# A change to a kernel

A Trainium2 kernel in raw Bass. Each change is traced through the code before it is run; then its result is given, and at the end why.

## The inputs

From the reference program:

~~~python
D_MODEL = 1024
BATCH = 1
SEQ = 512
DEPTH = 2
MLA_HEADS = 8
MLA_NOPE = 64
MLA_ROPE = 32
MLA_V = 64
MLA_Q_RANK = 768
MLA_KV_RANK = 256
DSA_HEADS = 4
DSA_DIM = 64
IDX_HEADS = 8
IDX_DIM = 32
DSA_TOPK_MAX = 256
RET_HEADS = 4
RET_DK = 64
RET_DV = 64
RET_CHUNK = 128
D_FF = 4 * D_MODEL
ROPE_THETA = 10000.0
EPS = 1e-6
Q_BLOCK = 128
MIX_WIDTH = MLA_HEADS * MLA_V + DSA_HEADS * DSA_DIM + RET_HEADS * RET_DV
MLA_COLS = (MLA_Q_RANK, MLA_KV_RANK, MLA_ROPE)
DSA_COLS = (DSA_HEADS * DSA_DIM, DSA_DIM, DSA_DIM, IDX_HEADS * IDX_DIM, IDX_DIM, IDX_HEADS)
RET_COLS = (RET_HEADS * RET_DK, RET_HEADS * RET_DK, RET_HEADS * RET_DV, RET_HEADS * RET_DV)
SPLITS = MLA_COLS + DSA_COLS + RET_COLS
IN_WIDTH = sum(SPLITS)
HEAD_DIM = 64
N_GDN = 6
N_NSA = 6
N_NSA_KV = 2
NSA_REP = N_NSA // N_NSA_KV
N_SB = 4
D_GDN = N_GDN * HEAD_DIM
D_NSA = N_NSA * HEAD_DIM
D_NSA_KV = N_NSA_KV * HEAD_DIM
D_SB = N_SB * HEAD_DIM
D_MIX = D_GDN + D_NSA + D_SB
GDN_CONV = 4
GDN_CHUNK = 64
def setup_inputs(seed=0):
    out = dict(first_inputs(seed))
    for name, value in second_inputs(seed + 1).items():
        if name != "x":
            out[name + "_2"] = value
    return out
def setup_inputs(seed=0):
    import zlib
    import numpy as np
    out = dict(_drawn_inputs(seed))
    spreads = {}
    factors = {'g_q': 6.91,
     'ln_mix_2': 4.99,
     'gdn_norm_2': 25.567,
     'nsa_pe_k_2': 8.0,
     'nsa_norm_2': 64.0,
     'sb_norm_2': 64.0,
     'ln_ffn_2': 7.472,
     'ln_ple_2': 64.0,
     'ple_norm_2': 185.747,
     'ln_final_2': 169.628,
     'nsa_pe_v_2': 8.0}
    for name, (base, spread) in spreads.items():
        noise = np.random.default_rng([zlib.crc32(name.encode()), seed]).standard_normal(out[name].shape)
        drawn = base * np.exp(spread * noise) if base else spread * noise
        out[name] = jnp.asarray(drawn.astype(out[name].dtype))
    for name, factor in factors.items():
        out[name] = (out[name] * factor).astype(out[name].dtype)
    return out
~~~

## The kernel

This version passes the check below. Parts that the changes do not touch are left out, as marked.

~~~python
import math
from contextlib import ExitStack, contextmanager
import numpy as np
import concourse.bass as bass
from concourse import mybir
from concourse.alu_op_type import AluOpType as ALU
F32 = mybir.dt.float32
F32R = mybir.dt.float32r
I32 = mybir.dt.int32
ACT = mybir.ActivationFunctionType
AX = mybir.AxisListType
P = 128
SEQ = 512
TT = SEQ // P
# ... lines 15 to 42 left out
HD = 64
GDN_H, NSA_H, NSA_G, SB_H = 6, 6, 2, 4
# ... lines 45 to 48 left out
N_CMP = (SEQ - CMP_LEN) // CMP_STRIDE + 1
# ... lines 50 to 108 left out
        self.ps = ctx.enter_context(nc.psum_tensor("ps", [P, 8, BANK], F32))
        self.x = self.sb("x", [P, TT, DM])
        self.x_ssq = self.sb("x_ssq", [P, TT])
        self.block, self.now, self.signals, self.sync_before, self.end = None, [], {}, {}, None
# ... lines 113 to 118 left out
    def tile(self, name, shape, dt=F32, **where):
        return self.nc.sbuf_tensor(name + self.tag, shape, dt, **where)
# ... lines 121 to 147 left out
        at = {}
# ... lines 149 to 153 left out
    def load_up_to(self, sp, end, first=0, slot_read=None):
        end = min(end, self.may_load)
# ... lines 156 to 171 left out
class SplitWeights:
# ... lines 173 to 183 left out
    def part(self, j, half, k):
        w = self.plan[j][3]
        return self.buf[:, j % 2, half, k * w:(k + 1) * w]
    def make_hi(self, act, j):
# ... lines 188 to 192 left out
        src, g, row = self.c.chunk(self.first + j), self.gain.get(j), self.plan[j][0]
        for k in range(self.plan[j][1]):
            if g is None:
                self.c.nc.scalar.copy(self.part(j, 0, k), src[:, k, :]).then_inc(self.hi_made, 1)
# ... lines 197 to 199 left out
    def make_lo(self, dve, j):
        if not j < self.n:
            return
        src, g, row = self.c.chunk(self.first + j), self.gain.get(j), self.plan[j][0]
        for k in range(self.plan[j][1]):
# ... lines 205 to 208 left out
            else:
                self.c.nc.vector.scalar_tensor_tensor(
                    out=self.part(j, 1, k), in0=src[:, k, :], scalar=g[:, row + k:row + k + 1],
                    in1=self.part(j, 0, k).bitcast(F32), op0=ALU.mult, op1=ALU.subtract).then_inc(self.lo_made, 1)
# ... lines 213 to 220 left out
    nc.tensor.matmul(bank, sh, mh, start=start, stop=False)
    nc.tensor.matmul(bank, sh, ml, start=False, stop=False)
    return nc.tensor.matmul(bank, sl, mh, start=False, stop=stop)
def norm_transpose(c, name, src, groups, gain, half, hl, load=None):
    nc = c.nc
    G = len(groups)
# ... lines 227 to 282 left out
def gemm_tokens(c, name, aT, k_tiles, n_chunks, out, add=None, k0=0):
    nc = c.nc
    deep = [q[1][1] for q in c.queue[c.used:]]
    cols, at = [], 0
# ... lines 287 to 295 left out
    with ExitStack() as ctx, c.stage(name, "hi", "lo", "filled", "act_kept", "dve_kept") as (
# ... lines 297 to 324 left out
        def keep(engine, n, scalar):
            _, _, n0, width = w.plan[cols[n][0]]
            for t in range(TT):
# ... lines 328 to 334 left out
                if scalar:
                    nc.scalar.copy(out(t, n0, width), bank).then_inc(act_kept, 1)
# ... lines 337 to 367 left out
        r, to = slice(HD * (f % 2), HD * (f % 2 + 1)), slice(HD * (1 - f % 2), HD * (2 - f % 2))
        self.nc.vector.tensor_tensor(self.qhl[to, f // 2, f % 2, :], self.qT[r, f // 2, :],
                                     self.qhl[r, f // 2, f % 2, :].bitcast(F32), ALU.subtract).then_inc(done, 1)
def transpose_tiles(c, name, jobs, also_pool=None, also_act=None, first_dve=None, wait_source=None, by_dve=None,
# ... lines 372 to 378 left out
    def halves(i, dst):
# ... lines 380 to 383 left out
    with c.stage(name, "turned", "act_kept", "dve_kept", "made", "acted", goes_on=goes_on) as (
# ... lines 385 to 389 left out
        def kept(engine, i):
            if i in by_dve:
                engine.wait_ge(dve_kept, by_dve.index(i) + 1)
            else:
                engine.wait_ge(act_kept, by_act.index(i) + 1)
# ... lines 395 to 433 left out
        def _(dve):
            if first_dve is not None:
                first_dve(dve, made)
            for i, (src, m, dst, scale) in enumerate(jobs):
                if i in split:
                    dve.wait_ge(act_kept, by_act.index(i) + 1)
# ... lines 440 to 449 left out
def transpose_split(c, name, src, hl, n):
    nc = c.nc
    with c.stage(name, "turned", "his") as (block, turned, his):
# ... lines 453 to 459 left out
        def _(act):
            for k in range(n):
                act.wait_ge(turned, k + 1)
                nc.scalar.copy(hl[:, 0, k, :], c.banks(k)).then_inc(his, 1)
# ... lines 464 to 468 left out
def relu_squared_gemm(c, name, hl, F, u):
    nc = c.nc
    per_chunk, deep = 4, DM // P // 4
    with ExitStack() as ctx:
        r = ctx.enter_context(c.tile(name + "r", [P, 4, SEQ], F32))
        y = ctx.enter_context(c.tile(name + "y", [P, 4, SEQ], F32))
        with c.stage(name, "hi", "lo", "filled", "relu_done", "squared", "his", "los") as (
# ... lines 476 to 501 left out
            def _(act):
                made = 0
                for g in range(F // per_chunk):
# ... lines 505 to 507 left out
                    for b in range(per_chunk):
# ... lines 509 to 516 left out
                        if f:
                            act.wait_ge(squared, f)
                            nc.scalar.copy(u[:, 0, f - 1, :], y[:, (f - 1) % 4, :]).then_inc(his, 1)
                act.wait_ge(squared, F)
                nc.scalar.copy(u[:, 0, F - 1, :], y[:, (F - 1) % 4, :]).then_inc(his, 1)
# ... lines 522 to 543 left out
class TokenSplit:
    def __init__(self, c, hl, src, turned, his, los):
        self.c, self.hl, self.src = c, hl, src
# ... lines 547 to 553 left out
    def views(self, t, b):
        bank = self.c.banks(2 * t + b).rearrange("p (k n) -> p k n", n=P)
        part = lambda half: self.hl[:, half, 4 * b:4 * b + 4, t * P:(t + 1) * P]
        return bank, part(0), part(1)
    def high(self, act, t):
        for b in range(2):
            bank, hi, _ = self.views(t, b)
            act.wait_ge(self.turned, 2 * t + b + 1)
            self.c.nc.scalar.copy(hi, bank).then_inc(self.his, 1)
# ... lines 563 to 572 left out
    def __init__(self, c, w, parts, aT, k0, x, split, sems, free, ready, scaled=None):
        self.c, self.w, self.parts, self.aT, self.k0, self.x, self.split = c, w, parts, aT, k0, x, split
        self.filled, self.added, self.squares, self.meaned, self.rooted, self.rows = sems
        self.free, self.ready = free, ready
        self.k_tiles = sum(w.plan[j][1] for j in parts[0])
        self.ssq, self.rstd, self.junk, self.xn, self.half = scaled or (None,) * 5
# ... lines 579 to 608 left out
        dst = self.x[:, t, n0:n0 + width]
# ... lines 610 to 635 left out
        front, back = self.parts[1]
# ... lines 637 to 722 left out
        for i, (half, t) in enumerate(pairs_of_tiles(0, 1)):
# ... lines 724 to 733 left out
    def __init__(self, c, ssq, rstd, half, junk, sems, order=(0, 1, 2, 3)):
        self.c, self.ssq, self.rstd, self.half, self.junk, self.order = c, ssq, rstd, half, junk, order
# ... lines 736 to 757 left out
class Projection:
    def __init__(self, c, w, cols, aT, out, sems, free, ready, rstd=None, bank=None, act_tiles=(0, 2)):
        self.c, self.w, self.cols, self.aT, self.out, self.rstd = c, w, cols, aT, out, rstd
        self.bank = bank or (lambda n, t: (n % 2) * TT + t)
        self.filled, self.act_kept, self.dve_kept = sems
        self.free, self.ready = free, ready
# ... lines 764 to 784 left out
    def wait_kept(self, pe, n, t):
        if t in self.act_tiles:
            pe.wait_ge(self.act_kept, len(self.act_tiles) * n + self.act_tiles.index(t) + 1)
        else:
            pe.wait_ge(self.dve_kept, len(self.dve_tiles) * n + self.dve_tiles.index(t) + 1)
# ... lines 790 to 833 left out
class IndexSearch:
# ... lines 835 to 840 left out
    def tile(self, t):
        return self.score[:, SCORE_AT[t]:SCORE_AT[t] + (t + 1) * P]
# ... lines 843 to 860 left out
    def keep_queries(self, act, banks):
        act.wait_ge(self.turned, 1)
        self.c.nc.scalar.copy(self.qiT[:, 0, :], self.c.banks(banks[0]))
        self.c.nc.scalar.copy(self.qiT[:, 1, :], self.c.banks(banks[1])).then_inc(self.act_kept, 1)
# ... lines 865 to 1200 left out
class DeltaGates:
    def __init__(self, c, zab, rows, half, qkv, g, a, e, ea, norm, sq, sems):
        self.c, self.zab, self.rows, self.half, self.qkv, self.g = c, zab, rows, half, qkv, g
# ... lines 1204 to 1206 left out
        W = GDN_H * HD
# ... lines 1208 to 1269 left out
    def total(self, dve, t):
        dve.wait_ge(self.squared, t + 1)
        self.c.nc.vector.tensor_reduce(self.norm[:, t, :], self.sq[:, t % 2, :].rearrange("p (h d) -> p h d", d=HD),
                                       AX.X, ALU.add).then_inc(self.summed, 1)
# ... lines 1274 to 1280 left out
    def scale(self, dve):
        nc, H = self.c.nc, GDN_H
# ... lines 1283 to 1288 left out
        nc.vector.tensor_tensor(self.q4, self.q4, wide(self.norm[:, :, 0:H]), ALU.mult).then_inc(self.normed, 1)
        nc.vector.tensor_tensor(self.k4, self.k4, wide(self.norm[:, :, H:]), ALU.mult).then_inc(self.normed, 1)
        nc.vector.tensor_tensor(self.v4, self.v4, wide(self.g["beta"]), ALU.mult).then_inc(self.normed, 1)
def projections_b(c, hl, cols, rows, half, proj, zab, qkv, g, sT, scratch, cos, sin, pos_i, small_loads, end):
# ... lines 1293 to 1302 left out
    with ExitStack() as ctx:
# ... lines 1304 to 1309 left out
        with c.stage("bin", "hi", "lo", "final_meaned", "final_rooted", "final_rows",
# ... lines 1311 to 1401 left out
            def keep_turned_act(act, f):
                act.wait_ge(c_turned, f + 1)
                nc.scalar.copy(*turned_view(f)).then_inc(c_act, 1)
# ... lines 1405 to 1697 left out
class ReluSquared:
    def __init__(self, c, w, j0, i, F, hl, u, r, y, sems, free):
        self.c, self.w, self.j0, self.base, self.F, self.hl = c, w, j0, i * F, F, hl
        self.u, self.r, self.y, self.free, self.n_group = u, r, y, free, i * F // 4
# ... lines 1702 to 1723 left out
    def high(self, act, f):
        act.wait_ge(self.squared, self.base + f + 1)
        self.c.nc.scalar.copy(self.u[:, 0, f, :], self.y[:, f % 4, :]).then_inc(self.his, 1)
# ... lines 1727 to 1842 left out
class ConvGate:
    def __init__(self, c, w, j0, i, F, hl, weight, u, acc, silus, sems, free):
        self.c, self.w, self.j0, self.i, self.F, self.hl, self.weight = c, w, j0, i, F, hl, weight
        self.u, self.acc, self.silus, self.free = u, acc, silus, free
# ... lines 1847 to 1880 left out
        cw, a, bank = self.weight(f), self.acc[:, (self.all + f) % 4, :], self.c.banks(f % 8)
# ... lines 1882 to 1902 left out
    def high(self, act, m):
        act.wait_ge(self.timed, self.base + m + 1)
        self.c.nc.scalar.copy(self.u[:, 0, m, :], self.silus[:, m, :]).then_inc(self.his, 1)
# ... lines 1906 to 1935 left out
class LayerTail:
# ... lines 1937 to 1940 left out
        self.ssq, self.rstd, self.junk, self.half, self.row, self.row_dram = ssq, rstd, junk, half, row, row_dram
# ... lines 1942 to 1951 left out
    def high_p(self, act):
        for k in range(2):
            act.wait_ge(self.p_turned, k + 1)
            self.c.nc.scalar.copy(self.pT[:, 0, k, :], self.c.banks(k)).then_inc(self.p_his, 1)
# ... lines 1956 to 2267 left out
def softmax_attention(c, name, heads, meanwhile=None, beside=None, ready=None, guest=None,
# ... lines 2269 to 2272 left out
    with ExitStack() as ctx:
# ... lines 2274 to 2281 left out
        with c.stage(name, "scores", "maxed", "probs", "turned", "probsT", "outs", "kept", "step", "pool_step",
# ... lines 2283 to 2340 left out
            def _(dve):
                step = Steps(dve, step_sem)
                for i in range(U + 5):
                    if i < U:
# ... lines 2345 to 2350 left out
                        nc.vector.tensor_reduce(negmax[:, i % 8:i % 8 + 1], c.ps[:, i % NS, 0:nk],
                                                AX.X, ALU.max, negate=True).then_inc(maxed, 1)
# ... lines 2353 to 2371 left out
            def _(act):
                for i in range(U + 3):
# ... lines 2374 to 2387 left out
                    if 0 <= u < U:
# ... lines 2389 to 2392 left out
                        nc.scalar.copy(pT[:, u % 2, 0:nk], c.ps[:, 4 + u % 2, 0:nk]).then_inc(probsT, 1)
def retention(c, name, qT, kT, v, decay, out, gate, g_ret, var, beside, queries,
# ... lines 2395 to 2397 left out
    with c.stage(name, "dots", "inners", "outs", "kept", "step", "squares", "q_his", "q_los", "sums", "gated",
# ... lines 2399 to 2435 left out
        def _(dve):
# ... lines 2437 to 2448 left out
            for h in range(RET_H):
                dve.wait_ge(squares, h + 1)
                nc.vector.tensor_reduce(var[:, :, h], sq[:, h], AX.X, ALU.add).then_inc(sums, 1)
# ... lines 2452 to 2459 left out
        def _(act):
# ... lines 2461 to 2466 left out
            for h in range(RET_H):
# ... lines 2468 to 2470 left out
                nc.scalar.copy(out[:, :, h, :], o).then_inc(kept, 1)
    return kept, q_his, q_los, sums, gated
def group_norm(nc, pool, step, out, gate, sums, half):
    shape = [P, TT, RET_H, HD]
    wide = lambda r: r.unsqueeze(3).broadcast_to(shape)
    step(nc.gpsimd.tensor_scalar(sums, sums, 1.0 / HD, EPS, ALU.mult, ALU.add))
    step(nc.gpsimd.tensor_tensor(sums, sums, half[:, 0:1].unsqueeze(2).broadcast_to([P, TT, RET_H]), ALU.pow))
    step(nc.gpsimd.tensor_tensor(out, out, wide(sums), ALU.mult))
    step(nc.gpsimd.tensor_tensor(out, out, gate, ALU.mult))
def head_norm(c, name, src, heads, gain, dst, half, center=False, gate=None, scratch=None):
    nc = c.nc
    shape = [P, TT, heads, HD]
    with ExitStack() as ctx:
# ... lines 2484 to 2486 left out
        with c.stage(name, "summed", "power", "rstd", "step") as (
                block, summed, power, rstd, step_sem):
            @block.gpsimd
            def _(pool):
# ... lines 2491 to 2493 left out
                nc.gpsimd.tensor_tensor(
                    ssq, ssq, half[:, 0:1].unsqueeze(2).broadcast_to([P, TT, heads]),
                    ALU.pow).then_inc(rstd, 1)
            @block.vector
            def _(dve):
                step = Steps(dve, step_sem)
                z = src
                if center:
                    step(nc.vector.tensor_reduce(mean[:], src, AX.X, ALU.add))
                    step(nc.vector.tensor_scalar(mean[:], mean[:], -1.0 / HD, None, ALU.mult))
                    step(nc.vector.tensor_tensor(y, src, mean[:].unsqueeze(3).broadcast_to(shape), ALU.add))
                    z = y
                step(nc.vector.tensor_tensor(sq, z, z, ALU.mult))
                nc.vector.tensor_reduce(ssq, sq, AX.X, ALU.add).then_inc(summed, 1)
# ... lines 2508 to 2514 left out
                nc.vector.tensor_tensor(dst, sq, ssq.unsqueeze(3).broadcast_to(shape), ALU.mult)
class RotationTables:
# ... lines 2517 to 2522 left out
    def vector(self, dve):
# ... lines 2524 to 2536 left out
        step(nc.vector.tensor_tensor(ang[:], pos[:].unsqueeze(2).broadcast_to(shape),
                                     self.inv.unsqueeze(1).broadcast_to(shape), ALU.mult))
# ... lines 2539 to 2541 left out
        for part in (c1, c2, c3, c4):
            step(nc.vector.scalar_tensor_tensor(out=ang[:], in0=k[:], scalar=-part, in1=ang[:],
# ... lines 2544 to 2553 left out
def conv_gemm(c, name, hl, widths, taps, weight, acc, silu_out, times=None):
# ... lines 2555 to 2558 left out
    blocks = sum(sizes)
    F, u = times or (blocks, None)
    with ExitStack() as ctx, c.stage(name, "hi", "lo", "filled", "convolved", "silus", "step", "timed",
# ... lines 2562 to 2568 left out
        def _(pe):
            for g, size in enumerate(sizes):
                if starts[g] + size > 8:
                    pe.wait_ge(convolved, starts[g] + size - 8)
                for j in range(g * deep, (g + 1) * deep):
                    row, kt = w.plan[j][0:2]
                    for b in range(size):
                        for k in range(kt):
                            if b == 0:
                                w.wait_tile(pe, j, k)
                            s = slice(b * P, (b + 1) * P)
                            ins = product(nc, c.banks((starts[g] + b) % 8),
                                          (w.part(j, 0, k)[:, s], w.part(j, 1, k)[:, s]),
# ... lines 2582 to 2585 left out
                        elif row + kt == 8:
                            ins.then_inc(filled, 1)
        @block.vector
        def _(dve):
# ... lines 2590 to 2595 left out
            for g, size in enumerate(sizes):
# ... lines 2597 to 2619 left out
            for m in range(max(0, blocks - F - 2), blocks - F):
                low(m)
        @block.scalar
        def _(act):
            def high(m):
                if m >= 0:
                    act.wait_ge(timed, m + 1)
                    nc.scalar.copy(u[:, 0, m, :], silu_out(m)).then_inc(his, 1)
            made = 0
            for g, size in enumerate(sizes):
# ... lines 2630 to 2638 left out
            if F < blocks:
                high(blocks - F - 1)
        if F < blocks:
            @block.gpsimd
            def _(pool):
                pool.wait_ge(silus, F)
                for f in range(F, blocks):
# ... lines 2646 to 2651 left out
    end = c.end
# ... lines 2653 to 2691 left out
class HeadNorm:
    def __init__(self, nc, src, gain, half, sq, ssq, sems):
        self.nc, self.src, self.gain, self.half, self.sq, self.ssq = nc, src, gain, half, sq, ssq
# ... lines 2695 to 2698 left out
    def total(self, dve):
        dve.wait_ge(self.squared, 1)
        self.nc.vector.tensor_reduce(self.ssq, self.sq, AX.X, ALU.add).then_inc(self.summed, 1)
# ... lines 2702 to 2705 left out
    def root(self, pool):
# ... lines 2707 to 2709 left out
        self.nc.gpsimd.tensor_tensor(self.ssq, self.ssq, self.half[:, 0:1].unsqueeze(2).broadcast_to(self.shape[0:3]),
                                     ALU.pow).then_inc(self.powered, 1)
    def scale(self, dve):
        dve.wait_ge(self.powered, 2)
        dve.wait_ge(self.squared, 1 + TT)
        self.nc.vector.tensor_tensor(self.src, self.src, self.ssq.unsqueeze(3).broadcast_to(self.shape), ALU.mult)
def delta_inverse(c, name, g, kT, kbT, qT, LT, attnT, dec, X, XT, whole, Y, M, norm_of, z4, z_gain, fade_keys):
    nc = c.nc
    H = GDN_H
    sizes = [2, 4, 8, 16, 32, 64]
    units = [(s, h) for s in sizes for h in range(H)]
    U, both = len(units), len(units) - H
    sl = [slice(t * P, (t + 1) * P) for t in range(TT)]
    four = lambda m: m.unsqueeze(1).broadcast_to([P, TT, P])
    by4 = lambda a: a.rearrange("p (t n) -> p t n", t=TT)
    W = TT * HD
    low, high = slice(0, HD), slice(HD, P)
# ... lines 2727 to 2732 stand in the diff
                 "powered") as (
            block, rows, row_masked, decays, dots, decayed, LT_made, cleared, cut, started, turned, X_kept, Ys, Y_kept,
            Zs, masked, XT_grown, M_turned, X_grown, *norm_sems):
        norm = norm_of(norm_sems)
# ... lines 2737 to 2745 stand in the diff
                if h >= 2:
                    pe.wait_ge(X_kept, h - 1)
                turn(6 + h % 2, XT[:, h, :]).then_inc(turned, 1)
            for h in range(H):
                b, pair = HD * (h % 2), h // 2
                if h >= 2:
                    pe.wait_ge(decays, h - 1)
                for t in range(TT):
                    ins = nc.tensor.matmul(c.ps[:, h % 2, sl[t]], g["gcum"][:, t, h:h + 1].broadcast_to([P, P]),
                                           c.ident, start=True, stop=True)
                ins.then_inc(rows, 1)
                if h >= 2:
                    pe.wait_ge(LT_made, h - 1)
                for bank, rhs in ((2, kbT), (4, qT)):
                    for t in range(TT):
                        ins = nc.tensor.matmul(c.ps[:, bank + h % 2, sl[t]], kT[b:b + HD, pair, sl[t]],
                                               rhs[b:b + HD, pair, sl[t]], start=True, stop=True)
                ins.then_inc(dots, 1)
                if h >= 3:
                    turn_start(h - 3)
            for h in range(H - 3, H):
                turn_start(h)
            for i in range(U + 4):
                if i < U:
                    s, h = units[i]
                    if i < H:
                        pe.wait_ge(X_kept, i + 1)
                    else:
                        pe.wait_ge(X_grown, i - H + 1)
                    if i >= 2:
                        pe.wait_ge(Y_kept, i - 1)
# ... lines 2777 to 2790 stand in the diff
                    s, h = units[u]
                    pe.wait_ge(Y_kept, u + 1)
                    if u >= 2:
# ... lines 2794 to 2807 stand in the diff
                    pe.wait_ge(masked, m + 1)
                    if m >= 2:
                        pe.wait_ge(X_grown, m - 1)
                    turn(4 + m % 2, M[:, m % 8, :]).then_inc(M_turned, 1)
        @block.scalar
        def _(act):
            def keep_start(h):
                act.wait_ge(turned, h + 1)
                nc.scalar.copy(X[:, h, :], c.ps[:, 6 + h % 2, 0:W]).then_inc(X_kept, 1)
            for h in range(H):
                act.wait_ge(row_masked, h + 1)
                if h >= 2:
                    act.wait_ge(decayed, h - 1)
                for t in range(TT):
                    ins = nc.scalar.activation(dec[:, h % 2, sl[t]], c.ps[:, h % 2, sl[t]], ACT.Exp,
                                               bias=g["minus_g"][:, t, h:h + 1])
                ins.then_inc(decays, 1)
                if h >= 3:
                    keep_start(h - 3)
            for h in range(H - 3, H):
                keep_start(h)
            for i, (s, h) in enumerate(units):
# ... lines 2830 to 2841 stand in the diff
                dve.wait_ge(rows, h + 1)
                r = by4(c.banks(h % 2))
                nc.vector.tensor_tensor(r, r, four(c.cst("inclT")), ALU.add).then_inc(row_masked, 1)
            mask_rows(0)
            for h in range(H):
                if h + 1 < H:
                    mask_rows(h + 1)
                dve.wait_ge(decays, h + 1)
                dve.wait_ge(dots, h + 1)
                d = dec[:, h % 2, :]
# ... lines 2852 to 2860 stand in the diff
                    s, h = units[i]
                    dve.wait_ge(Zs, i + 1)
                    if s == HD:
                        nc.vector.tensor_scalar(whole4[low, h, :, high], by4(c.ps[low, 2 + i % 2, 0:W]), -1.0, None,
                                                ALU.mult).then_inc(masked, 1)
                    else:
                        if i >= 8:
                            dve.wait_ge(XT_grown, i - 7)
                            dve.wait_ge(M_turned, i - 7)
                        nc.vector.tensor_tensor(by4(M[:, i % 8, :]), by4(c.ps[:, 2 + i % 2, 0:W]),
                                                c.cst(f"high{s}").unsqueeze(1).broadcast_to([P, TT, HD]), ALU.mult
                                                ).then_inc(masked, 1)
                m = i - 2
                if 0 <= m < both:
                    h = units[m][1]
                    dve.wait_ge(M_turned, m + 1)
                    if m < H:
                        dve.wait_ge(X_kept, m + 1)
                    else:
                        dve.wait_ge(X_grown, m - H + 1)
                    nc.vector.tensor_tensor(X[:, h, :], X[:, h, :], c.ps[:, 4 + m % 2, 0:W], ALU.add
# ... lines 2882 to 2891 left out
        def _(pool):
            nc.gpsimd.memset(whole4[high, :, :, low], 0.0).then_inc(cleared, 1)
# ... lines 2894 to 2896 left out
            for h in range(H):
                xt = by4(XT[:, h, :])
                pool.wait_ge(cut, h + 1)
                nc.gpsimd.tensor_tensor(xt, xt, c.cst("ident64").unsqueeze(1).broadcast_to([P, TT, HD]), ALU.add
# ... lines 2901 to 2903 left out
            for i, (s, h) in enumerate(units):
                if i == 14:
                    norm.root(pool)
                if 20 <= i < 20 + TT:
                    t = i - 20
                    nc.gpsimd.tensor_tensor(z4[:, t], z4[:, t], z_gain.broadcast_to([P, H, HD]), ALU.mult)
                if s == HD:
                    continue
                pool.wait_ge(masked, i + 1)
                if i >= H:
                    pool.wait_ge(XT_grown, i - H + 1)
                else:
                    pool.wait_ge(started, i + 1)
                nc.gpsimd.tensor_tensor(XT[:, h, :], XT[:, h, :], M[:, i % 8, :], ALU.add).then_inc(XT_grown, 1)
def delta_scan(c, name, g, XT, attnT, qeT, vb, minus_wT, vn, out, z4, half):
    nc = c.nc
    H = GDN_H
    A = H // 2
    sl = [slice(t * P, (t + 1) * P) for t in range(TT)]
    own = lambda h: slice(h * HD, (h + 1) * HD)
    two = lambda pair: slice(pair * P, (pair + 1) * P)
    halves = [(slice(b * HD, (b + 1) * HD), b) for b in range(2)]
    with ExitStack() as ctx:
        sb = lambda n, s: ctx.enter_context(c.tile(name + n, s, F32))
        S, faded = sb("S", [P, 2, A, P]), sb("faded", [P, A, HD])
        sq, ssq = sb("sq", [P, 2, H, HD]), sb("ssq", [P, TT, H])
        with c.stage(name, "ws", "ws_kept", "news", "news_kept", "outs", "outs_kept", "grown", "states", "cleared",
# ... lines 2931 to 2934 left out
            def _(pe):
                for pair in range(A):
                    for h in (2 * pair, 2 * pair + 1):
                        b = HD * (h % 2)
                        for t in range(TT):
                            ins = nc.tensor.matmul(c.ps[b:b + HD, pair, sl[t]], g["kbe"][:, t, own(h)],
                                                   XT[:, h, sl[t]], start=True, stop=True)
                    ins.then_inc(ws, 1)
                for t in range(TT):
# ... lines 2944 to 2948 left out
                    for pair in range(A):
# ... lines 2950 to 2952 left out
                        for h in (2 * pair, 2 * pair + 1):
                            ins = nc.tensor.matmul(c.ps[:, new, own(h)], XT[:, h, sl[t]], vb[:, t, own(h)],
# ... lines 2955 to 2959 left out
                    if t < TT - 1:
                        for h in range(H):
# ... lines 2962 to 2976 left out
            def _(act):
# ... lines 2978 to 2980 left out
                for t in range(TT):
                    o = c.ps[:, (4, 7)[t % 2], 0:H * HD].rearrange("p (h d) -> p h d", d=HD)
# ... lines 2983 to 2986 left out
                    nc.scalar.copy(out[:, t], o).then_inc(outs_kept, 1)
            def wide(t):
                return ssq[:, t, :].unsqueeze(2).broadcast_to([P, H, HD])
            @block.gpsimd
            def _(pool):
                nc.gpsimd.memset(S[:], 0.0).then_inc(cleared, 1)
                for t in range(TT):
# ... lines 2994 to 2997 left out
                    nc.gpsimd.tensor_tensor(ssq[:, t, :], ssq[:, t, :], half[:, 0:H], ALU.pow).then_inc(powered, 1)
# ... lines 2999 to 3005 left out
            def _(dve):
                by_pair = g["etot"].rearrange("p t (a b) -> p t a b", b=2)
                def total(t):
                    dve.wait_ge(squared, t + 1)
                    nc.vector.tensor_reduce(ssq[:, t, :], sq[:, t % 2], AX.X, ALU.add).then_inc(summed, 1)
                dve.wait_ge(cleared, 1)
                for t in range(TT):
# ... lines 3013 to 3015 left out
                    nc.vector.tensor_copy(vn[:, t % 2, :], c.ps[:, (3, 6)[t % 2], 0:H * HD]).then_inc(news_kept, 1)
# ... lines 3017 to 3027 left out
                    if t >= 1:
                        for r, b in halves:
                            ins = nc.vector.tensor_tensor(
                                faded[r], S[r, t % 2, :, r], by_pair[r, t, :, b].unsqueeze(2).broadcast_to([HD, A, HD]),
# ... lines 3032 to 3037 left out
                    for r, b in halves:
# ... lines 3039 to 3045 left out
class CompressedTail:
# ... lines 3047 to 3049 left out
    def __init__(self, c, tiles, work, queries, gates, out, score_at, sems, wait_kept):
# ... lines 3051 to 3053 left out
        (self.scores, self.step_sem, self.centred, self.exps, self.masked, self.p_turned, self.p_kept, self.outs,
# ... lines 3055 to 3071 left out
    def tensor(self, pe, i):
        c, nc = self.c, self.c.nc
        for a, at in enumerate(self.turned_at):
            if i == at:
                pe.wait_ge(self.masked, 1)
                if a:
                    pe.wait_ge(self.outs_kept, a)
                for t in range(TT):
                    ins = nc.tensor.transpose(c.ps[0:2 * NW, self.BANK, t * P:(t + 1) * P],
                                              self.s[:, a, t].rearrange("p b n -> p (b n)"), c.ident)
# ... lines 3082 to 3090 left out
    def scalar(self, act, i):
        nc = self.c.nc
        if i in self.HIGH_AT:
            self.queries.high(act, 2 + self.HIGH_AT.index(i)).then_inc(self.q_his, 1)
# ... lines 3095 to 3097 left out
        for a, at in enumerate(self.turned_at):
            if i == at:
                act.wait_ge(self.p_turned, a + 1)
                nc.scalar.copy(self.pT[:, a, :], self.c.ps[0:2 * NW, self.BANK, :]).then_inc(self.p_kept, 1)
# ... lines 3102 to 3104 left out
    def by_tile(self, m):
        return m.rearrange("p (t n) -> p t n", n=N_CMP).unsqueeze(2).broadcast_to([P, TT, 2, N_CMP])
    def vector(self, dve, i):
# ... lines 3108 to 3113 left out
        if i in self.LOW_AT:
            self.query_low(dve, 2 + self.LOW_AT.index(i))
        if i == self.ADD_AT:
            dve.wait_ge(self.scores, 1)
            dve.wait_ge(self.padded, 3)
            for a in range(NSA_H // 2):
                bank, at = self.score_at(a)
                ins = nc.vector.tensor_tensor(
                    self.s[:, a, :, :, 0:N_CMP], c.ps[:, bank, at:at + TT * 2 * NW].rearrange(
                        "p (t b n) -> p t b n", t=TT, b=2)[:, :, :, 0:N_CMP], self.by_tile(c.cst("cmp_neg")), ALU.add)
            step(ins)
        if i == self.LEAST_AT:
            step(nc.vector.tensor_reduce(self.each, self.flat, AX.X, ALU.max))
            nc.vector.tensor_tensor(self.flat, self.flat, self.each.unsqueeze(2).broadcast_to(wide),
                                    ALU.subtract).then_inc(self.centred, 1)
        if i == self.SEEN_AT:
            dve.wait_ge(self.exps, 1)
            for a in range(NSA_H // 2):
                ins = nc.vector.tensor_tensor(self.s[:, a, :, :, 0:N_CMP], self.s[:, a, :, :, 0:N_CMP],
                                              self.by_tile(c.cst("cmp_seen")), ALU.mult)
            ins.then_inc(self.masked, 1)
        if i == self.SUM_AT:
            dve.wait_ge(self.masked, 1)
            step(nc.vector.tensor_reduce(self.each, self.flat, AX.X, ALU.add))
# ... lines 3138 to 3142 left out
        for a, at in enumerate(self.turned_at):
            if i == at + 3:
                dve.wait_ge(self.outs, a + 1)
                nc.vector.tensor_tensor(self.out[:, :, 2 * a:2 * a + 2, :], c.banks(self.BANK).rearrange(
                    "p (t b d) -> p t b d", t=TT, b=2), self.st[:, a].unsqueeze(3).broadcast_to([P, TT, 2, HD]),
                                        ALU.mult).then_inc(self.outs_kept, 1)
                dve.wait_ge(self.outs_kept, a + 1)
def turned_and_compressed(c, name, turns, pads, w2, pe_tiles, kv2T, qT, queries, gates, out, mask_product, ctx):
# ... lines 3151 to 3154 left out
    H, G, N = NSA_H, NSA_G, N_CMP
# ... lines 3156 to 3159 left out
    A = H // 2
# ... lines 3161 to 3168 left out
    with c.stage(name, "turned", "act_kept", "dve_kept", "pe_here", "biased", "silus", "small", "small_kept",
                 "scores", "step", "centred", "exps", "masked", "p_turned", "p_kept", "outs", "outs_kept", "padded", "q_his", "q_los",
                 goes_on=True) as (
            block, turned, act_kept, dve_kept, pe_here, biased, silus, small, small_kept, scores, step_sem, centred,
            exps, masked, p_turned, p_kept, outs, outs_kept, padded, q_his, q_los):
        def wait_kept(engine, i):
            if i in by_dve:
                engine.wait_ge(dve_kept, by_dve.index(i) + 1)
            else:
                engine.wait_ge(act_kept, by_act.index(i) + 1)
        work = kv2T[:].rearrange("p i g n -> p (i g n)")
        tail = CompressedTail(c, (s[:], st[:], pT, vc),
# ... lines 3181 to 3183 left out
                              (scores, step_sem, centred, exps, masked, p_turned, p_kept, outs, outs_kept, padded,
                               q_his, q_los, pe_here, small_kept), wait_kept)
        def own_half(f):
            return slice(HD * (f % 2), HD * (f % 2 + 1))
        def halves(i):
# ... lines 3189 to 3194 left out
        def _(pool):
            for at, pad in enumerate([kc[:], vc[:], s[:]] + pads):
                if at:
                    pool.wait_ge(padded, at)
                nc.gpsimd.memset(pad, 0.0).then_inc(padded, 1)
        @block.sync
        def _(sp):
            c.load_up_to(sp, first + 2 + RING, first, lambda sp, i: sp.wait_ge(c.chunk_used, i + 1))
        @block.tensor
        def _(pe):
            def turn(i):
                src = turns[i][0]
                if i >= 4:
                    wait_kept(pe, i - 4)
                for t in range(TT):
# ... lines 3210 to 3219 stand in the diff
                wt = c.chunk(first + i)
                pe.wait_ge(pe_here, 1)
                wait_kept(pe, 2 * i)
                wait_kept(pe, 2 * i + 1)
                for m in range(CMP_LEN // 2):
                    o, r = m // 8, 2 * (m % 8)
                    ins = nc.tensor.matmul(hid_ps[i], wt[:, m, :], windows[i][:, :, o:o + NB, r],
                                           start=(m == 0), stop=(m == CMP_LEN // 2 - 1))
                ins.then_inc(c.chunk_used, 1)
            for i in range(7):
                turn(i)
            hidden(0)
            turn(7)
# ... lines 3233 to 3261 left out
        def _(act):
            def keep(i):
                act.wait_ge(turned, i + 1)
                if i in split:
                    ins = nc.scalar.copy(turns[i][1].hi, c.ps[:, i % 4, :])
                else:
                    for dst, src in halves(i):
# ... lines 3269 to 3272 left out
            def silu(i):
                act.wait_ge(c.chunk_used, first + i + 1)
                nc.scalar.copy(bias[:, i:i + 1], hid_ps[i][:, 0, NB - 1:NB]).then_inc(biased, 1)
# ... lines 3276 to 3294 left out
        def _(dve):
            def keep(i):
                dve.wait_ge(turned, i + 1)
                if i in split:
                    dve.wait_ge(act_kept, by_act.index(i) + 1)
# ... lines 3300 to 3304 left out
                else:
                    for dst, src in halves(i):
# ... lines 3307 to 3313 left out
            for a, b in zip(mask_product, (c.ident, c.causal)):
# ... lines 3315 to 3318 left out
            def spread(dst, src):
                for at, group in dst:
                    n = at.shape[1]
                    ins = nc.vector.tensor_copy(at, src[:, group].unsqueeze(1).broadcast_to(
# ... lines 3323 to 3327 left out
            for b in range(2):
                r, ones = slice(HD * b, HD * (b + 1)), group_of(b).index(1)
# ... lines 3330 to 3336 left out
            for b in range(2):
                r, ones = slice(NW * b, NW * b + N), group_of(b).index(1)
# ... lines 3339 to 3346 left out
def stick_breaking(c, name, qT, kT, v, out, other):
# ... lines 3348 to 3350 left out
    with ExitStack() as ctx:
# ... lines 3352 to 3356 left out
        xo, gain, half = other
# ... lines 3358 to 3360 left out
        with c.stage(name, "squared", "summed", "powered", "hidden", "dots", "masked", "act_step", "logs", "softs", "suffix", "sums", "joined", "weights",
                     "outs", "kept") as (block, squared, summed, powered, hidden, dots, masked, act_step, logs, softs, suffix, sums, joined,
                                         weights, outs, kept):
            @block.tensor
            def _(pe):
                for i in range(U + 8):
                    if i < U:
                        h, j = units[i]
                        b, pair = HD * (h % 2), h // 2
                        if i >= 4:
                            pe.wait_ge(masked, i - 3)
# ... lines 3372 to 3376 left out
                    if 0 <= u < U:
# ... lines 3378 to 3382 left out
                        ins = nc.tensor.matmul(bank, c.cst("minus_from"), sp_[:, h % 2, j, 0:SEQ - j * P],
                                               start=True, stop=(j == TT - 1))
                        if j < TT - 1:
# ... lines 3386 to 3390 left out
                            ins = nc.tensor.matmul(bank[:, P:], c.cst("minus_ones"), later, start=False, stop=True)
# ... lines 3392 to 3412 left out
            def _(act):
                nc.scalar.preload_act_table_set("natural_log_exp_and_others")
                for i in range(U + 3):
                    if i < U:
# ... lines 3417 to 3419 left out
                        act.wait_ge(masked, i + 1)
# ... lines 3421 to 3436 left out
            def _(dve):
                nc.vector.tensor_copy(hide[:, 0:P], c.cst("strictT")).then_inc(hidden, 1)
                nc.vector.memset(hide[:, P:], 0.0).then_inc(hidden, 1)
                dve.wait_ge(hidden, 2)
                for i in range(U + 3):
                    if i < U:
# ... lines 3443 to 3446 left out
                        nc.vector.tensor_tensor(z[:, i % 3, 0:w], c.ps[:, i % 4, 0:w], hide[:, 0:w],
                                                ALU.add).then_inc(masked, 1)
# ... lines 3449 to 3467 left out
                    if 4 <= i < 4 + TT:
                        t = i - 4
                        dve.wait_ge(squared, t + 1)
                        nc.vector.tensor_reduce(ssq[:, t], sq[:, t], AX.X, ALU.add).then_inc(summed, 1)
                    if 8 <= i < 8 + TT:
                        t = i - 8
                        dve.wait_ge(squared, TT)
                        nc.vector.tensor_tensor(xo[:, t], xo[:, t], gain.unsqueeze(1).broadcast_to(shape[0:1] + shape[2:]),
                                                ALU.mult).then_inc(squared, 1)
                    if 13 <= i < 13 + TT:
# ... lines 3478 to 3480 left out
                        nc.vector.tensor_tensor(xo[:, t], xo[:, t], ssq[:, t].unsqueeze(2).broadcast_to(
# ... lines 3482 to 3492 left out
            def _(pool):
                for h in range(SB_H):
                    if h == 2:
# ... lines 3496 to 3498 left out
                        nc.gpsimd.tensor_tensor(ssq[:], ssq[:], half[:, 0:1].unsqueeze(2).broadcast_to(shape[0:3]),
# ... lines 3500 to 3517 left out
    for dim in (32, 64):
# ... lines 3519 to 3546 left out
        where, at = {}, 0
# ... lines 3548 to 3552 left out
def first_block(c, d, cst, layers=DEPTH):
# ... lines 3554 to 3558 left out
    half = cst("half")
# ... lines 3560 to 3578 left out
def first_layer(c, gains, g_ret, tables, decay, half, first_loads, late_load, last):
# ... lines 3580 to 3582 left out
    end = c.end
    right = ExitStack() if end is None else end.right
    hl = split_tile(right) if end is None else end.hl
    with ExitStack() as ctx2:
# ... lines 3587 to 3592 left out
        with ExitStack() as ctx3:
# ... lines 3594 to 3614 left out
            def centre_values(dve, done, i):
                rv = heads(A_RV, RET_H, RET_D)
                if i == 8:
                    nc.vector.tensor_reduce(vsum[:], rv, AX.X, ALU.add).then_inc(done, 1)
# ... lines 3619 to 3690 left out
    at, where = 0, {}
# ... lines 3692 to 3699 left out
def second_block(c, d, cst, pos_i, layers=DEPTH):
    c.cst, c.tag = cst, ""
    half = cst("half")
# ... lines 3703 to 3721 left out
    end = c.end
# ... lines 3723 to 3805 left out
def gated_delta(c, mix, zab, qkv, g, rows, half):
    nc = c.nc
    W = GDN_H * HD
# ... lines 3809 to 3811 left out
    with ExitStack() as ctx:
# ... lines 3813 to 3821 left out
        for src, dst in ((qkv[:, :, W:2 * W], kT), (qkv[:, :, 0:W], qT), (g["kb"], kbT), (g["qe"], qeT)):
# ... lines 3823 to 3837 left out
        LT, attnT, XT = (work[:, 6 * i:6 * i + 6, :] for i in (0, 1, 3))
# ... lines 3839 to 3844 left out
        with ExitStack() as ctx1:
            sb1 = lambda n, s: ctx1.enter_context(c.tile("b_" + n, s, F32))
            sq, ssq = sb1("sbsq", [P, TT, SB_H, HD])[:], sb1("sbssq", [P, TT, SB_H])[:]
            delta_inverse(c, "dinv", g, kT, kbT, qT, LT, attnT, dec, half_X, half_XT, XT,
                          packed(hT[:, 0:2, :], 4), packed(hT[:, 2:6, :], 8),
                          lambda sems: HeadNorm(nc, out_s, rows["sb_norm"].unsqueeze(1), half, sq, ssq, sems), z4,
# ... lines 3851 to 3853 left out
def program(nc, d, out):
# ... lines 3855 to 3857 left out
    with ctx:
        c = Core(nc, ctx)
        pos = c.sb("pos_i", [P, TT], I32)
        for which, where in (("a", where_a), ("b", where_b)):
            with nc.sbuf_tensor("const_" + which, [P, width(where)], F32) as ct:
                cst = lambda n, ct=ct, where=where: ct[:, where[n][0]:where[n][1]]
# ... lines 3864 to 3938 left out
~~~

## The check

Each version is built for the chip and then run in the instruction-level simulator with its race detector on. The run must end, and the outputs must be finite and agree with the reference within bounds. A version can fail by a data race, a semaphore race, a deadlock, NaN or inf, wrong values, a read of memory that it has not written, or a refusal by the build. The simulator fills memory that was never written with NaN and refuses most reads of bytes that still belong to an earlier tile. The race detector takes semaphore waits and drains, with what follows from them, as order. Queue order serves between TensorE's matmuls and transposes, except in the row-tile case below; on another engine it does not order a compute instruction's write after an earlier compute instruction's read, whatever the distance. It also counts as data races, when nothing orders them, two engines on one PSUM bank and 32-partition quadrant, reads included; two matmuls from different row tiles of one tiling mode into one bank and quadrant; and two Pool instructions in which different Q7 cores both read or both write the same 16 partitions, the cores being counted from each operand's start partition. A wait on an engine's compute instruction covers its earlier compute instructions. Most reads of SBUF or PSUM bytes last written under another tensor's name are refused, padding included.

## Change 1, to the kernel above

~~~diff
--- before.py
+++ after.py
@@ -2727,6 +2727,9 @@
     halves = (low, high)
     ps = lambda bank, t, r: c.ps[r, bank, t * HD:(t + 1) * HD]
     tile = lambda a, t, r: a[r, t * HD:(t + 1) * HD]
+    swapped = lambda t, r: (2 * (t // 2) + halves.index(r), halves[t % 2])
+    blocks = [(t + b, halves[(b + d) % 2]) for t in range(0, TT, 2) for d in range(2) for b in range(2)]
+    two_by_two = lambda a: a.rearrange("p (t b n) -> p t b n", b=2, n=HD)
     LT4, whole4 = (a.rearrange("p h (t n) -> p h t n", t=TT) for a in (LT, whole))
     with c.stage(name, "rows", "row_masked", "decays", "dots", "decayed", "LT_made", "cleared", "cut", "started", "turned",
                  "X_kept", "Ys", "Y_kept", "Zs", "masked", "XT_grown", "M_turned", "X_grown", "squared", "summed",
@@ -2737,9 +2740,8 @@
         @block.tensor
         def _(pe):
             def turn(bank, src):
-                for t in range(TT):
-                    for r in halves:
-                        ins = nc.tensor.matmul(ps(bank, t, r), tile(src, t, r), c.ident[r, r], start=True, stop=True)
+                for a in range(0, W, P):
+                    ins = nc.tensor.transpose(c.ps[:, bank, a:a + P], src[:, a:a + P], c.ident)
                 return ins
             def turn_start(h):
                 pe.wait_ge(started, h + 1)
@@ -2777,14 +2779,13 @@
                     else:
                         pe.wait_ge(decays, H)
                         pe.wait_ge(LT_made, H)
-                    for t in range(TT):
+                    for t, r in blocks:
                         if s < HD:
-                            for r in halves:
-                                ins = nc.tensor.matmul(ps(i % 2, t, r), LT4[r, h, t, r], tile(X[:, h, :], t, r),
-                                                       start=True, stop=True)
-                        else:
-                            ins = nc.tensor.matmul(ps(i % 2, t, high), LT4[low, h, t, high], tile(X[:, h, :], t, low),
-                                                   start=True, stop=True)
+                            ins = nc.tensor.matmul(ps(i % 2, *swapped(t, r)), LT4[r, h, t, r],
+                                                   tile(X[:, h, :], t, r), start=True, stop=True)
+                        elif r == low:
+                            ins = nc.tensor.matmul(ps(i % 2, *swapped(t, high)), LT4[low, h, t, high],
+                                                   tile(X[:, h, :], t, low), start=True, stop=True)
                     ins.then_inc(Ys, 1)
                 u = i - 2
                 if 0 <= u < U:
@@ -2794,14 +2795,14 @@
                         pe.wait_ge(masked, u - 1)
                     if u >= H:
                         pe.wait_ge(XT_grown, u - H + 1)
-                    for t in range(TT):
+                    for t, r in blocks:
+                        at = swapped(t, r)
                         if s < HD:
-                            for r in halves:
-                                ins = nc.tensor.matmul(ps(2 + u % 2, t, r), tile(Y[:, u % 4, :], t, r),
-                                                       tile(XT[:, h, :], t, r), start=True, stop=True)
-                        else:
-                            ins = nc.tensor.matmul(ps(2 + u % 2, t, low), tile(Y[:, u % 4, :], t, high),
-                                                   tile(XT[:, h, :], t, high), start=True, stop=True)
+                            ins = nc.tensor.matmul(ps(2 + u % 2, *at), tile(Y[:, u % 4, :], *at),
+                                                   tile(XT[:, h, :], *at), start=True, stop=True)
+                        elif r == high:
+                            ins = nc.tensor.matmul(ps(2 + u % 2, t, low), tile(Y[:, u % 4, :], *at),
+                                                   tile(XT[:, h, :], *at), start=True, stop=True)
                     ins.then_inc(Zs, 1)
                 m = i - 4
                 if 0 <= m < both:
@@ -2830,12 +2831,15 @@
                 act.wait_ge(Ys, i + 1)
                 if i >= 4:
                     act.wait_ge(Zs, i - 3)
-                r = slice(0, P) if s < HD else high
-                nc.scalar.copy(Y[r, i % 4, :], c.ps[r, i % 2, 0:W]).then_inc(Y_kept, 1)
-                if s == HD:
+                if s < HD:
+                    nc.scalar.copy(Y[:, i % 4, :], c.ps[:, i % 2, 0:W]).then_inc(Y_kept, 1)
+                else:
+                    nc.scalar.copy(two_by_two(Y[:, i % 4, :])[:, :, 1, :], two_by_two(c.ps[:, i % 2, 0:W])[:, :, 1, :]
+                                   ).then_inc(Y_kept, 1)
                     act.wait_ge(XT_grown, i - H + 1)
-                    for r in halves:
-                        nc.scalar.copy(whole4[r, h, :, r], by4(XT[r, h, :]))
+                    for b, r in enumerate(halves):
+                        for a, half in enumerate(halves):
+                            nc.scalar.copy(whole4[r, h, a::2, r], two_by_two(XT[half, h, :])[:, :, b, :])
         @block.vector
         def _(dve):
             def mask_rows(h):
@@ -2852,9 +2856,11 @@
                 nc.vector.tensor_tensor(LT[:, h, :], c.banks(2 + h % 2), d, ALU.mult).then_inc(decayed, 1)
                 nc.vector.tensor_tensor(attnT[:, h, :], c.banks(4 + h % 2), d, ALU.mult).then_inc(LT_made, 1)
                 dve.wait_ge(LT_made, h + 1)
-                for r in halves:
-                    ins = nc.vector.tensor_tensor(by4(XT[r, h, :]), LT4[r, h, :, r],
-                                                  c.cst("high1")[r].unsqueeze(1).broadcast_to([HD, TT, HD]), ALU.mult)
+                for b, r in enumerate(halves):
+                    for a, half in enumerate(halves):
+                        ins = nc.vector.tensor_tensor(
+                            two_by_two(XT[half, h, :])[:, :, b, :], LT4[r, h, a::2, r],
+                            c.cst("high1")[r].unsqueeze(1).broadcast_to([HD, TT // 2, HD]), ALU.mult)
                 ins.then_inc(cut, 1)
             for i in range(U + 2):
                 if i < U:
@@ -3210,10 +3216,8 @@
                     part, twice = src(t)
                     dst = c.ps[:, i % 4, t * P:(t + 1) * P]
                     if twice:
-                        for r in (0, HD):
-                            ins = nc.tensor.matmul(dst[r:r + HD], part, c.ident, start=True, stop=True)
-                    else:
-                        ins = nc.tensor.transpose(dst, part, c.ident)
+                        part = part.unsqueeze(1).broadcast_to([P, 2, HD])
+                    ins = nc.tensor.transpose(dst, part, c.ident)
                 ins.then_inc(turned, 1)
             def hidden(i):
                 c.wait_chunk(pe, first + i)
~~~

### Trace

1. Hunks in order.
 - Hunk 1 adds `swapped`, `blocks` and `two_by_two`, index helpers only.
 - Hunk 2 makes `turn` two full transposes per call instead of eight 64-row matmuls. It writes banks 6, 7 (start) and 4, 5 (M); semaphores `turned` and `M_turned` are unchanged.
 - Hunk 3 moves the Y products in banks 0, 1 to `swapped(t, r)`; `Ys` is unchanged.
 - Hunk 4 moves the Z products in banks 2, 3; `Zs` is unchanged.
 - Hunk 5 changes the ScalarE copies into `Y` and `whole4`.
 - Hunk 6 changes the VectorE cut into `XT`.
 - Hunk 7 replaces two matmuls per doubled part by one transpose with a broadcast input, in banks 0 to 3 of the other stage.

2. Helpers. `swapped(0, low)` = (0, low); `swapped(0, high)` = (1, low); `swapped(1, low)` = (0, high); `swapped(1, high)` = (1, high). `blocks` for t = 0 gives, with d = 0, (0, low), (1, high); with d = 1, (0, high), (1, low). The t = 2 part repeats this as (2, low), (3, high), (2, high), (3, low). All eight blocks occur once. `halves.index(r)` compares slices by value, which works.

3. `turn`. W = 4 · 64 = 256, so a is 0 and 128. Does a whole transpose agree with `swapped`? Source columns a..a+63 hold block 2k and the next 64 hold block 2k+1. A transpose sends column half t % 2 to partition half t % 2, and row half r to column half r. That is `swapped`, applied to XT's layout it gives back X's. Both writes are from all 128 rows, so no row tile enters here, and the whole 256 columns are written before `keep_start` reads `0:W`.

4. VectorE cut. For r = `halves[b]` and a, the source `LT4[r, h, a::2, r]` is blocks t = a and a+2, shape [64, 2, 64]. The target `two_by_two(XT[half, h, :])[:, :, b, :]` is column blocks b and 2+b in partition half a. That equals `swapped(t, r)`. Both SBUF inputs start at r, so they share a quadrant; the output may start elsewhere. Four instructions cover XT, and `ins.then_inc(cut, 1)` sits on the last, which covers the earlier three.

5. Pool's additions. `xt` plus `ident64` uses [P, 64] repeated over blocks; each block is the transposed 64-square of the same index pair, so the diagonal falls in the same place. M is stored at the same swapped places as XT, and `XT + M` agrees.

6. Y products, trip i = 0, s = 2, h = 0, bank 0. The instruction is `nc.tensor.matmul(ps(i % 2, *swapped(t, r)), LT4[r, h, t, r], tile(X[:, h, :], t, r), ...)`. Contraction runs over 64 partitions r, so the row tile starts at 0 for low and at 64 for high. The output partitions are `halves[t % 2]`. By issue order:
 - (0, low): row tile 0, output partitions 0-63, columns 0-63.
 - (1, high): row tile 64, output 64-127, columns 64-127.
 - (0, high): row tile 64, output 0-63, columns 64-127.
 - (1, low): row tile 0, output 64-127, columns 0-63.
 So the first and third use different row tiles yet write quadrants 0 and 1 of bank 0. The second and fourth do the same in quadrants 2 and 3.

7. Are they ordered by anything? The only increment in the loop is `ins.then_inc(Ys, 1)` after the last matmul, and no wait stands among the eight. The pair order in `blocks` keeps each adjacent pair within one d apart in quadrants, but (1, high) is not a wait on (0, low): these two belong to different row tiles as well. The Trainium skill's page on PSUM says different row tiles may not access one bank at the same time and that software must synchronise them; two row tiles of one tiling mode into one bank × quadrant raise the collision even where columns are disjoint. Here the columns are disjoint, which does not help. Its TensorE page states that MATMULs start and end in program order yet overlap with starts about 4 ns apart across tiles, so start order is no separation.

8. Did the removed lines have this conflict? They wrote `ps(i % 2, t, r)` with rows r, so row tile 0 only reached partitions 0-63 and row tile 64 only 64-127. The conflict is new.

9. Z products, u = 0, bank 2. `at = swapped(t, r)`; operands lie on rows `at[1]` and the output on the same partitions for s < 64. Row tile 0 stays with quadrants 0 and 1, and row tile 64 with 2 and 3. This part closes clean. For s == HD only r = high passes: order (1), (0), (3), (2). Operand rows are `halves[t % 2]`, i.e. 64, 0, 64, 0, while all outputs are `ps(2 + u % 2, t, low)`. Again two row tiles share bank and quadrants 0, 1, with no wait between. For Y at s == HD only r = low passes, all from row tile 0, which is fine.

10. Values at the last stage. Y's odd column blocks in both partition halves are written: `swapped(t, high)` is (1, low), (1, high), (3, low), (3, high). The copy `[:, :, 1, :]` reads exactly those, so no unwritten PSUM is touched. `whole4[r, h, a::2, r]` reads XT at column block b of partition half a, the inverse of step 4. Arithmetic is therefore right, and F is not suggested by layout.

11. Waits. `act.wait_ge(XT_grown, i - H + 1)` still precedes the `whole4` copies, now under the `else`; `Y_kept` increments once per unit in either branch. No count changes, so nothing suggests a deadlock.

12. Doubled parts. `part.unsqueeze(1).broadcast_to([P, 2, HD])` enters `transpose` with `dst` [128, 128]. The free sizes multiply to 128, and a zero step in a stationary operand already appears as `g["gcum"]...broadcast_to([P, P])`. The result repeats the 64 rows in both halves, as before. Whether the builder accepts a three-dimensional transpose input is not visible; the verdict does not rest on it.

13. Weighing. The layout algebra is consistent and the counts hold. The Y products put row tiles 0 and 64 into the same bank and quadrants in the very first unit, on every schedule, with no semaphore between; the last Z units repeat it. A small residual chance goes to a build refusal of the transpose with a broadcast input. The forecast is a data race on PSUM, first met in bank 0 at i = 0 between (0, low) and (0, high).

Verdict before the run: it fails with a data race (chance of passing: 6 in 100).

### Result

The version was refused by the build.

~~~text
AssertionError: matmul: the stationary operand (lhsT) lowers to [[7752, 128], [0, 2], [1, 64]], which must be a [K, M] pattern with exactly one free dimension (got 3 dims including the partition dim); slice or rearrange lhsT so its free dims merge (the compiler back end: "RHS AP can only have one free dimension")
  line 3796, in attentions: guest = turned_and_compressed(c, "cmp", turns, pads, cols["w2"], cols["pe"], kv2T, qT, queries, gates,
  line 3209, in turned_and_compressed: @block.tensor
  line 3234, in _: turn(i)
  line 3220, in turn: ins = nc.tensor.transpose(dst, part, c.ident)
~~~

## Trying a fix

The message refuses `nc.tensor.transpose(dst, part, c.ident)`: its stationary operand is [[7752, 128], [0, 2], [1, 64]], hence two free dims. The line `part = part.unsqueeze(1).broadcast_to([P, 2, HD])` adds the [0, 2]. No single step repeats 64 columns, so each doubled part needs two products, one per output half. That refusal hides the conflicts that steps 6 and 9 found. A repair must also keep row tiles 0 and 64 apart by bank or quadrant: the Y products by bank, since row half decides block parity and banks 6 and 7 are idle once all X copies are made; the last Z products by output half, since their operand rows already give it. Both keep the swapped layout and the full transposes without waits between products.

~~~diff
--- before.py
+++ after.py
@@ -2772,5 +2772,5 @@
                     s, h = units[i]
                     if i < H:
-                        pe.wait_ge(X_kept, i + 1)
+                        pe.wait_ge(X_kept, H)
                     else:
                         pe.wait_ge(X_grown, i - H + 1)
@@ -2782,5 +2782,5 @@
                     for t, r in blocks:
                         if s < HD:
-                            ins = nc.tensor.matmul(ps(i % 2, *swapped(t, r)), LT4[r, h, t, r],
+                            ins = nc.tensor.matmul(ps(i % 2 + 6 * halves.index(r), *swapped(t, r)), LT4[r, h, t, r],
                                                    tile(X[:, h, :], t, r), start=True, stop=True)
                         elif r == low:
@@ -2802,5 +2802,5 @@
                                                    tile(XT[:, h, :], *at), start=True, stop=True)
                         elif r == high:
-                            ins = nc.tensor.matmul(ps(2 + u % 2, t, low), tile(Y[:, u % 4, :], *at),
+                            ins = nc.tensor.matmul(ps(2 + u % 2, *at), tile(Y[:, u % 4, :], *at),
                                                    tile(XT[:, h, :], *at), start=True, stop=True)
                     ins.then_inc(Zs, 1)
@@ -2833,5 +2833,8 @@
                     act.wait_ge(Zs, i - 3)
                 if s < HD:
-                    nc.scalar.copy(Y[:, i % 4, :], c.ps[:, i % 2, 0:W]).then_inc(Y_kept, 1)
+                    for b in range(2):
+                        ins = nc.scalar.copy(two_by_two(Y[:, i % 4, :])[:, :, b, :],
+                                             two_by_two(c.ps[:, i % 2 + 6 * b, 0:W])[:, :, b, :])
+                    ins.then_inc(Y_kept, 1)
                 else:
                     nc.scalar.copy(two_by_two(Y[:, i % 4, :])[:, :, 1, :], two_by_two(c.ps[:, i % 2, 0:W])[:, :, 1, :]
@@ -2868,6 +2871,9 @@
                     dve.wait_ge(Zs, i + 1)
                     if s == HD:
-                        nc.vector.tensor_scalar(whole4[low, h, :, high], by4(c.ps[low, 2 + i % 2, 0:W]), -1.0, None,
-                                                ALU.mult).then_inc(masked, 1)
+                        for a, half in enumerate(halves):
+                            ins = nc.vector.tensor_scalar(
+                                whole4[low, h, a::2, high], two_by_two(c.ps[half, 2 + i % 2, 0:W])[:, :, 1, :],
+                                -1.0, None, ALU.mult)
+                        ins.then_inc(masked, 1)
                     else:
                         if i >= 8:
@@ -3217,6 +3223,8 @@
                     dst = c.ps[:, i % 4, t * P:(t + 1) * P]
                     if twice:
-                        part = part.unsqueeze(1).broadcast_to([P, 2, HD])
-                    ins = nc.tensor.transpose(dst, part, c.ident)
+                        for r in (0, HD):
+                            ins = nc.tensor.matmul(dst[r:r + HD], part, c.ident, start=True, stop=True)
+                    else:
+                        ins = nc.tensor.transpose(dst, part, c.ident)
                 ins.then_inc(turned, 1)
             def hidden(i):
~~~

The doubled parts return to patterns the build accepted. Each Y bank now receives one row tile, and in each Z bank row tiles 0 and 64 write different quadrants. Waiting for `X_kept` at H frees banks 6 and 7 first; the starting copies depend on no Y product, so no deadlock follows. `Y_kept` and `masked` still rise once per unit. The remaining risk lies in left-out lines that might use those banks, and in layout code of the change that the build may not have reached. Chance of passing: 80 in 100.

The patched version passed the check.

The run confirms that the patched version builds and passes; it was not run on a chip. The patch cures the refusal but gives up the single transpose per doubled part. "each doubled part needs two products" is too strong: a part stored doubled would need one. "by bank or quadrant" is too strong as well: a semaphore wait between products of different row tiles would also keep them apart. No run tested the bank or quadrant hunks alone. Bank 6 needs five X copies, so unit 0's wait for `H`, six, orders slightly more than needed.

## Why change 1 failed

The rule that decides the case comes from the message: a stationary operand is a `[K, M]` pattern with exactly one free dimension. Two free dimensions of more than one element each merge only where the outer step equals the inner step times the inner count. Here the outer step is 0 and the product is 1 · 64, so they do not merge. Before the change each matmul took the plain `part`, and the output slice `dst[r:r + HD]` did the doubling.

On a chip. The build refuses this version, so no program exists and nothing reaches a chip.

The trace in hindsight. Step 12 went wrong. It likened the operand to `g["gcum"]...broadcast_to([P, P])`, said that acceptance "is not visible", and moved on. That precedent is `g["gcum"][:, t, h:h + 1].broadcast_to([P, P])`, one column repeated, so one free dimension with step 0. The changed line nests its repeat over 64 columns, which could be seen before the run; whether the builder allows it needed the matmul's operand rule.

Step 13 then left a refusal only "a small residual chance" and forecast the race. A refusal comes before any simulation, so no race could be reported.

Step 8 is too wide where it says that row tile 0 "only reached partitions 0-63" and row tile 64 only 64-127. At `s == HD` the removed lines wrote `ps(i % 2, t, high)` from rows `low`, and `ps(2 + u % 2, t, low)` from rows `high`. Each such unit used one row tile per bank, and the waits for `Y_kept` and `masked` came between it and the bank's earlier unit, so the removed lines still had no such conflict.

The suspected second fault of steps 6, 7 and 9 was never run, since the one run without the refused operand had that part patched too. The patched version no longer has it: each row half of the Y products has its own bank, `i % 2 + 6 * halves.index(r)`, and the last Z products write `ps(2 + u % 2, *at)`, so row half and output half coincide.

To carry over. When a change passes a broadcast or reshaped view to a transpose or as a matmul's stationary operand, write out its step and count pairs and check that the free dimensions merge into one; a one-dimensional step 0 broadcast elsewhere is no precedent for a nested one.
